# A change to a kernel

A Trainium2 kernel in Tile. Each change is traced through the code before it is run; then its result is given, and at the end why.

## The inputs

From the reference program:

~~~python
D_MODEL = 1024
BATCH = 1
SEQ = 512
DEPTH = 2
A_HEADS = 16
A_KV_HEADS = 4
A_HEAD_DIM = 64
A_REP = A_HEADS // A_KV_HEADS
IDX_HEADS = 8
IDX_DIM = 64
IDX_TOPK_MAX = 256
Q_BLOCK = 128
A_Q = A_HEADS * A_HEAD_DIM
A_KV = A_KV_HEADS * A_HEAD_DIM
A_IN = A_Q + 2 * A_KV + IDX_HEADS * IDX_DIM + IDX_DIM + IDX_HEADS
A_SPLITS = (A_Q, A_Q + A_KV, A_Q + 2 * A_KV, A_Q + 2 * A_KV + IDX_HEADS * IDX_DIM,
            A_Q + 2 * A_KV + IDX_HEADS * IDX_DIM + IDX_DIM)
B_HEADS = 4
B_DK = D_MODEL // 2 // B_HEADS
B_DV = D_MODEL // B_HEADS
B_GATE_RANK = 16
B_GATE_TAU = 16.0
B_CHUNK = 64
B_QK = B_HEADS * B_DK
B_V = B_HEADS * B_DV
B_IN = 2 * B_QK + 2 * B_V + B_GATE_RANK
B_SPLITS = (B_QK, 2 * B_QK, 2 * B_QK + B_V, 2 * B_QK + 2 * B_V)
D_FF = 4 * D_MODEL
ROPE_THETA = 500000.0
ROT_DIM = A_HEAD_DIM // 4
LN_EPS = 1e-5
RMS_EPS = 1e-6
DN_ALPHA = (2 * DEPTH) ** 0.25
DN_BETA = (8 * DEPTH) ** -0.25
N_A_LAYERS = (DEPTH + 1) // 2
N_B_LAYERS = DEPTH // 2
DEPTH_2 = 1
def setup_inputs(seed=0):
    out = dict(first_inputs(seed))
    for name, value in second_inputs(seed + 1).items():
        if name != "x":
            out[name + "_2"] = value
    return out
def setup_inputs(seed=0):
    import zlib
    import numpy as np
    out = dict(_drawn_inputs(seed))
    spreads = {}
    factors = {'b_b_a': 5.668,
     'b_g_norm': 8.0,
     'norm_mix_g_2': 8.0,
     'q_norm_g_2': 8.0,
     'k_norm_g_2': 8.0,
     'conv_b_2': 200.0,
     'mlstm_norm_g_2': 31.79,
     'norm_ffn_g_2': 11.503,
     'final_norm_g_2': 22.954}
    for name, (base, spread) in spreads.items():
        noise = np.random.default_rng([zlib.crc32(name.encode()), seed]).standard_normal(out[name].shape)
        drawn = base * np.exp(spread * noise) if base else spread * noise
        out[name] = jnp.asarray(drawn.astype(out[name].dtype))
    for name, factor in factors.items():
        out[name] = (out[name] * factor).astype(out[name].dtype)
    return out
~~~

## The kernel

This version passes the check below. Parts that the changes do not touch are left out, as marked.

~~~python
from contextlib import ExitStack, contextmanager
import numpy as np
import concourse.bass as bass
import concourse.tile as tile
from concourse import mybir
from concourse.masks import make_identity
from concourse._compat import with_exitstack
F32 = mybir.dt.float32
F32R = mybir.dt.float32r
I32 = mybir.dt.int32
AF = mybir.ActivationFunctionType
ALU = mybir.AluOpType
AX = mybir.AxisListType
PSUM = bass.MemoryType.PSUM
P = 128
S = 512
NT = S // P
D = 1024
KB = D // P
ALPHA = 4.0 ** 0.25
NEG = -1.0e30
TAKEN = -3.0e38
TWO_PI = 2.0 * np.pi
class Net:
    def __init__(self, ctx, tc, ins, out):
        self.tc, self.nc, self.ins, self.out = tc, tc.nc, ins, out
        nc = self.nc
        self.cp = ctx.enter_context(tc.tile_pool(name="cp", bufs=1))
        self.wp = ctx.enter_context(tc.tile_pool(name="wp", bufs=2))
        self.sp = ctx.enter_context(tc.tile_pool(name="sp", bufs=4))
        self.pp = ctx.enter_context(tc.tile_pool(name="pp", bufs=2, space=PSUM))
        self.xt = self.cp.tile([P, NT, D], F32, name="x_tok")
        self.xh = self.cp.tile([P, KB, S], F32R, name="xT_hi")
        self.xl = self.cp.tile([P, KB, S], F32R, name="xT_lo")
        self.ident = self.cp.tile([P, P], F32, name="ident")
# ... lines 36 to 43 left out
        was = self.tc.cur_priority
# ... lines 45 to 54 left out
    def mm(self, ps, lt, rt, first, last):
        self.nc.tensor.matmul(ps, lt, rt, start=first, stop=last)
    def mm3(self, ps, lh, ll, rh, rl, first, last):
        self.mm(ps, lh, rh, first, False)
        self.mm(ps, lh, rl, False, False)
        self.mm(ps, ll, rh, False, last)
    def lo(self, out, x, hi, eng=None):
        (eng or self.nc.vector).tensor_tensor(out, x, hi.bitcast(F32), op=ALU.subtract)
    def hi(self, out, x):
        self.nc.scalar.activation(out, x, AF.Copy)
    def split(self, hi, lo, x):
        self.hi(hi, x)
        self.lo(lo, x, hi)
    def bank(self, tag="t", dt=F32):
        return self.pp.tile([P, 512], dt, tag=tag, bufs={"a": 3, "t": 2, "s": 2, "o": 1}[tag], name="ps_" + tag)
    def wraw(self, srcs, kb, n, name="w"):
        with self.urgent():
            raw = self.wp.tile([P, 2048], F32, tag="raw", name=name + "r")[:, : kb * n]
            rv = raw.rearrange("p (k n) -> p k n", k=kb)
            for psl, ap in srcs:
                self.nc.sync.dma_start(rv[psl], ap)
        return raw, rv
    def wsplit(self, raw, kb, n, name="w", pieces=2):
        with self.urgent():
            wh = self.wp.tile([P, 2048], F32R, tag="wh", name=name + "h")[:, : kb * n]
            wl = self.wp.tile([P, 2048], F32R, tag="wl", name=name + "l")[:, : kb * n]
            step = -(-kb // pieces)
            for i, k0 in enumerate(range(0, kb, step)):
                sl = slice(k0 * n, min(kb, k0 + step) * n)
                self.hi(wh[:, sl], raw[:, sl])
                self.lo(wl[:, sl], raw[:, sl], wh[:, sl], self.nc.gpsimd if (i % 2 == 0) == self.pool_first else self.nc.vector)
        return (wh.rearrange("p (k n) -> p k n", k=kb), wl.rearrange("p (k n) -> p k n", k=kb))
    def wchunk(self, w, r0, kb, c0, n):
# ... lines 88 to 94 stand in the diff
        for t0 in ([tiles] if nck == 1 else [[t] for t in tiles] if serial else [tiles[i : i + 2] for i in range(0, len(tiles), 2)]):
            ps = {}
            for ci in range(nck):
                if ci not in got:
                    got[ci] = chunks[ci]()
                wh, wl, ks = got[ci]
                for t in t0:
                    if ci == 0:
                        ps[t] = self.bank("a")
                    for j, k in enumerate(ks):
                        ts = slice(t * P, (t + 1) * P)
                        self.mm3(ps[t][:, :n], ah(k)[:, ts], al(k)[:, ts], wh[:, j, :], wl[:, j, :],
# ... lines 107 to 112 stand in the diff
        def mk(i):
            return lambda: (*self.wchunk(w, r0 + i * 512, 4, c0, n), list(range(4 * i, 4 * i + 4)))
        return [mk(i) for i in range(kb // 4)]
    def proj_feat(self, w, c0, nblk, evac, late=False):
        xh, xl = self.xh, self.xl
        for b0 in range(0, nblk, 2):
            nb = min(2, nblk - b0)
            wh, wl = self.wchunk(w, 0, KB, c0 + b0 * P, nb * P)
            pss = [self.bank("a") for _ in range(nb)]
            parts = [slice(0, 3 * P), slice(3 * P, S)] if late and b0 == 0 else [slice(0, S)]
            for pi, part in enumerate(parts):
                for b in range(nb):
                    for k in range(KB):
                        sl = slice(b * P, (b + 1) * P)
                        self.mm3(pss[b][:, part], wh[:, k, sl], wl[:, k, sl], xh[:, k, part], xl[:, k, part],
# ... lines 128 to 139 stand in the diff
    def proj_narrow(self, wt, n):
        xh, xl = self.xh, self.xl
        wh, wl = wt
        ps = self.bank("a")
        for k in range(KB):
            self.mm3(ps[:n], wh[:, k, :], wl[:, k, :], xh[:, k, :], xl[:, k, :], k == 0, k == KB - 1)
        return ps
    def transpose_half(self, src, oh, ol, t, half, scale=None, shift=None):
        ps = self.bank()
        for j in range(4):
            self.nc.tensor.transpose(ps[:, j * P : (j + 1) * P], src[:, j * P : (j + 1) * P], self.ident)
        pv = ps.rearrange("p (k n) -> p k n", k=4)
        sl = (slice(None), slice(4 * half, 4 * half + 4), slice(t * P, (t + 1) * P))
        self.split(oh[sl], ol[sl], pv)
    def bcast_row(self, dst, row):
        self.nc.sync.dma_start(dst, row.unsqueeze(0).to_broadcast([P, row.shape[0]]))
    def ln_stats(self, src, st, h):
        self.nc.vector.bn_stats(st[:, h, :], src[:, h * 512 : (h + 1) * 512])
    def ln_tile(self, src, st, t, g, b, parts=True):
# ... lines 159 to 162 left out
        nc.scalar.activation(sd, mv[:, 1:2], AF.Sqrt, bias=self.const(1e-5), scale=1.0)
        rs = sp.tile([P, 1], F32, name="rs")
        nc.vector.reciprocal(rs, sd)
        for h in range(2):
            sl = slice(h * 512, (h + 1) * 512)
            x = self.xt[:, t, sl]
# ... lines 169 to 172 left out
def rotary_tables(net, pool, positions, inv):
# ... lines 174 to 176 left out
    pr = pool.tile([NT, P], F32, name="pos_r")
    nc.vector.tensor_copy(pr, pi)
    pt = net.bank("s")
# ... lines 180 to 213 left out
def rotate(net, pool, src, H, t, cc, ss):
# ... lines 215 to 217 left out
    nc.vector.tensor_tensor(a, src[:, :, 0:16], cc[:, t, :].unsqueeze(1).to_broadcast([P, H, 16]), op=ALU.mult)
    nc.vector.tensor_tensor(b[:, :, 0:8], src[:, :, 8:16], ss[:, t, 0:8].unsqueeze(1).to_broadcast([P, H, 8]), op=ALU.mult)
    nc.vector.tensor_tensor(b[:, :, 8:16], src[:, :, 0:8], ss[:, t, 8:16].unsqueeze(1).to_broadcast([P, H, 8]), op=ALU.mult)
    nc.vector.tensor_tensor(a, a, b, op=ALU.add)
    return a
def split_rot(net, pool, src, rot, hi, lo, scale=None):
    nc = net.nc
    for sl, x in ((slice(16, 64), src[:, :, 16:64]), (slice(0, 16), rot)):
        if scale is None:
            net.split(hi[:, :, sl], lo[:, :, sl], x)
        else:
            nc.scalar.activation(hi[:, :, sl], x, AF.Copy, scale=scale)
            nc.vector.scalar_tensor_tensor(lo[:, :, sl], x, scale, hi[:, :, sl].bitcast(F32), op0=ALU.mult, op1=ALU.subtract)
def transpose_stack(net, st, n, dst_of):
    nc = net.nc
    for j0 in range(0, n, 4):
        m = min(4, n - j0)
        ps = net.bank("t", F32R)
        for j in range(m):
# ... lines 237 to 278 stand in the diff
    xk = net.xk()
    with tc.tile_pool(name="da", bufs=1) as da:
        caus = da.tile([P, P], F32, name="caus")
# ... lines 282 to 299 stand in the diff
                    rot = rotate(net, dr, v8, 8, t, cc, ss)
                    st = dr.tile([P, 8, 2, 64], F32R, tag="st", name="hst")
                    split_rot(net, dr, v8, rot, st[:, :, 0, :], st[:, :, 1, :], scale)
                    sv = st.rearrange("p h a d -> p h (a d)")
                    transpose_stack(net, sv, 8, lambda j0, m: dst[:, h0 + j0 : h0 + j0 + m, (t - tofs) * P : (t - tofs + 1) * P])
# ... lines 305 to 311 stand in the diff
                nc.tensor.transpose(pt[:, :72], nar[:, t * P : (t + 1) * P], net.ident[:72, :72])
                nc.vector.tensor_scalar(iws[:, t, :], pt[:, 64:72], float(np.float32(8.0 ** -0.5)), None, op0=ALU.mult)
                kv = pt[:, 0:64].unsqueeze(1)
                rot = rotate(net, dr, kv, 1, t, cc, ss)
                st = dr.tile([P, 4, 64], F32R, name="ikst")
                split_rot(net, dr, kv, rot, st[:, 0:1, :], st[:, 2:3, :])
                nc.gpsimd.tensor_copy(st[:, 1, :], st[:, 0, :])
                nc.gpsimd.tensor_copy(st[:, 3, :], st[:, 2, :])
                pr = net.bank("t", F32R)
                sv = st.rearrange("p (a b) d -> p a (b d)", a=2)
# ... lines 322 to 328 stand in the diff
                scs[t] = sc
                for h in range(8):
                    ps = net.bank("s")
# ... lines 332 to 338 stand in the diff
                    else:
                        nc.vector.scalar_tensor_tensor(sc, rl, iws[:, t, h : h + 1], sc, op0=ALU.mult, op1=ALU.add)
                nc.vector.tensor_tensor(sc[:, W - P : W], sc[:, W - P : W], caus, op=ALU.subtract)
            def ev_kv(t, ps):
                v8 = ps.rearrange("p (h d) -> p h d", h=8)
                kv = v8[:, 0:4, :]
                rot = rotate(net, dr, kv, 4, t, cc, ss)
                st = dr.tile([P, 2, 4, 2, 64], F32R, tag="st", name="kst")
                split_rot(net, dr, kv, rot, st[:, 0, :, 0, :], st[:, 1, :, 0, :])
                nc.gpsimd.tensor_copy(st[:, 0, :, 1, :], st[:, 0, :, 0, :])
                nc.gpsimd.tensor_copy(st[:, 1, :, 1, :], st[:, 1, :, 0, :])
                tsl = slice(t * P, (t + 1) * P)
                for a, dst in ((0, kTh), (1, kTl)):
                    transpose_stack(net, st[:, a].rearrange("p h a d -> p h (a d)"), 4,
# ... lines 353 to 382 stand in the diff
        acc = op.tile([P, NT, D], F32, name="acc")
# ... lines 384 to 400 stand in the diff
    with tc.tile_pool(name="ml", bufs=1) as mp:
        g, b = load_ln(net, mp, I["ln_mlp_g"][i], I["ln_mlp_b"][i])
        acc = mp.tile([P, NT, D], F32, name="acc")
        st = mp.tile([P, NT, 2, 6], F32, name="st")
        hh = mp.tile([P, 8, S], F32R, name="hh")
        hl = mp.tile([P, 8, S], F32R, name="hl")
        NC = 4
        for c in range(NC):
            def ev_up(j, ps):
# ... lines 410 to 412 left out
                net.split(hh[:, j, :], hl[:, j, :], r)
            net.proj_feat(w_up, c * 1024, 8, ev_up, late=c == 0)
            for n in range(2):
                sl = slice(n * 512, (n + 1) * 512)
                def ev(t, ps):
                    if c == 0:
                        nc.vector.scalar_tensor_tensor(acc[:, t, sl], net.xt[:, t, sl], ALPHA, ps, op0=ALU.mult, op1=ALU.add)
                    else:
                        nc.vector.tensor_tensor(acc[:, t, sl], acc[:, t, sl], ps, op=ALU.add)
                    if c == NC - 1:
                        net.ln_stats(acc[:, t, :], st[:, t], n)
                        if n == 1:
                            net.ln_tile(acc[:, t, :], st[:, t], t, g, b, parts)
                            if after is not None:
                                after(t)
                net.proj_tok(lambda k: hh[:, k, :], lambda k: hl[:, k, :], net.wtok(w_dn, n * 512, 512, r0=c * 1024), 512, ev,
                             serial=c == NC - 1 and n == 1)
# ... lines 430 to 432 left out
def layer_b(net):
    nc, tc, I = net.nc, net.tc, net.ins
    w_in, w_o = I["b_w_in"][0], I["b_w_o"][0]
    xh, xl = net.xh, net.xl
    H, DV, C = 4, 256, P
    NCH = S // C
    with tc.tile_pool(name="gb", bufs=1) as gb, tc.tile_pool(name="gt", bufs=2) as gt:
# ... lines 440 to 446 left out
        qT = gb.tile([P, H, S], F32, name="gqT")
# ... lines 448 to 452 left out
        wnar = net.load_narrow(gb, w_in, 3072, 16)
        net.proj_feat(w_in, 0, 4, ev_q, late=True)
# ... lines 455 to 457 left out
        al = gt.tile([32, S], F32, tag="x", name="al")
        nc.gpsimd.memset(al, 1.0)
        ps = net.proj_narrow(wnar, 16)
# ... lines 461 to 505 left out
        for dst, c0 in ((r, 2048), (v, 1024)):
# ... lines 507 to 516 left out
        for c in range(NCH):
# ... lines 518 to 524 left out
            if c < NCH - 1:
# ... lines 526 to 530 left out
                pt = net.bank("t")
# ... lines 532 to 538 left out
            for hp in range(2):
                ps = net.bank("s")
                po.append(ps)
                for hh in range(2):
# ... lines 543 to 548 left out
                    nc.scalar.activation(y[:, h * DV : (h + 1) * DV], o, AF.Square, accum_out=ssq[:, h : h + 1])
            if c < NCH - 1:
                for hp in range(2):
                    ps = net.bank("a")
                    for hh in range(2):
# ... lines 554 to 557 left out
                            nc.vector.tensor_copy(st[h], o)
                        else:
                            nc.vector.scalar_tensor_tensor(st[h], st[h], el[:, h : h + 1], o, op0=ALU.mult, op1=ALU.add)
            sd = gt.tile([P, H], F32, name="sdv")
            nc.scalar.activation(sd, ssq, AF.Sqrt, scale=1.0 / DV, bias=net.const(1e-6))
            nc.vector.reciprocal(sd, sd)
            for h in range(H):
                es = slice(h * DV, (h + 1) * DV)
                nc.vector.scalar_tensor_tensor(y[:, es], po[h // 2][:, (h % 2) * DV : (h % 2 + 1) * DV], sd[:, h : h + 1],
# ... lines 567 to 574 stand in the diff
    have = {}
    def piece(cg, pool):
        if not have:
            cd = have["cd"] = pool.tile([P, KB], F32, name="cond")
            nc.sync.dma_start(cd, I["c_2"][0].rearrange("(k p) -> p k", p=P))
            nc.scalar.activation(cd, cd, AF.Silu)
            ones = have["ones"] = pool.tile([P, 1], F32R, name="ones1")
            nc.vector.tensor_copy(ones, net.const(1.0))
        cd, ones = have["cd"], have["ones"]
        acc = pool.tile([P, D], F32, name="mod_acc")
        for k in range(KB):
            raw = pool.tile([P, D], F32, name="mod_raw", bufs=3)
            nc.sync.dma_start(raw, w[k * P : (k + 1) * P, cg * D : (cg + 1) * D])
            if k == 0:
                nc.vector.tensor_scalar(acc, raw, cd[:, 0:1], None, op0=ALU.mult)
            else:
                nc.vector.scalar_tensor_tensor(acc, raw, cd[:, k : k + 1], acc, op0=ALU.mult, op1=ALU.add)
        ah = pool.tile([P, D], F32R, name="mod_h")
        al = pool.tile([P, D], F32R, name="mod_l")
        net.hi(ah, acc)
        net.lo(al, acc, ah)
# ... lines 596 to 598 left out
        for n in range(2):
            sl = slice(n * 512, (n + 1) * 512)
            ps = net.bank("s")
            net.mm(ps[0:1, :], ones, ah[:, sl], True, False)
            net.mm(ps[0:1, :], ones, al[:, sl], False, True)
# ... lines 604 to 623 left out
    nc.scalar.activation(sd, sd, AF.Sqrt, bias=net.const(1e-6), scale=1.0 / D)
# ... lines 625 to 627 left out
def rms_mod(net, pool, t, a, b, sq=None):
# ... lines 629 to 636 left out
        sl = slice(h * 512, (h + 1) * 512)
# ... lines 638 to 640 left out
def head_rms(net, pool, x, H, d, name, tag="hsq", bufs=2):
# ... lines 642 to 646 left out
    nc.scalar.activation(ss, ss, AF.Sqrt, bias=net.const(1e-6), scale=1.0 / d)
    nc.vector.reciprocal(ss, ss)
    return ss
def second(net):
    nc, tc, I = net.nc, net.tc, net.ins
    xh, xl = net.xh, net.xl
    w_in, w_out = I["w_in_2"][0], I["w_out_2"][0]
    H = 4
    xk = net.xk()
    with tc.tile_pool(name="sm", bufs=1) as sm:
# ... lines 657 to 661 left out
        oah = sm.tile([P, 4, S], F32R, name="oah")
        oal = sm.tile([P, 4, S], F32R, name="oal")
        cw = sm.tile([P, 48], F32, name="cw")
        with tc.tile_pool(name="sa", bufs=1) as sa:
            qT = sa.tile([P, 8, S], F32R, name="aqT")
            kTh = sa.tile([P, 2, S], F32R, name="akTh")
            kTl = sa.tile([P, 2, S], F32R, name="akTl")
            v = sa.tile([P, NT, 2, 64], F32, name="av")
            with tc.tile_pool(name="sr", bufs=2) as sr:
# ... lines 671 to 673 left out
                wnar = net.load_narrow(sr, w_in, 2816, 16)
                def rope(x, Hn, t, cg, sg):
                    rs = head_rms(net, sr, x, Hn, 64, f"a{Hn}", tag="xr", bufs=3)
                    v3 = lambda tl: tl[:, : Hn * 64].rearrange("p (h d) -> p h d", h=Hn)
                    raw = v3(sr.tile([P, 512], F32, tag="xr", name="xr", bufs=3))
# ... lines 679 to 692 left out
                def ev_q(t, ps):
# ... lines 694 to 697 left out
                    transpose_stack(net, st.rearrange("p h a d -> p h (a d)"), 8,
                                    lambda j0, m: qT[:, j0 : j0 + m, t * P : (t + 1) * P])
                net.proj_tok(*xk, net.wtok(w_in, 0, 512), 512, ev_q)
                def ev_kv(t, ps):
                    xn = rope(ps[:, 0:128], 2, t, tabs["ck"], tabs["sk"])
                    st = sr.tile([P, 2, 2, 2, 64], F32R, tag="st", name="kst", bufs=1)
                    net.split(st[:, 0, :, 0, :], st[:, 1, :, 0, :], xn)
                    nc.gpsimd.tensor_copy(st[:, 0, :, 1, :], st[:, 0, :, 0, :])
                    nc.gpsimd.tensor_copy(st[:, 1, :, 1, :], st[:, 1, :, 0, :])
                    tsl = slice(t * P, (t + 1) * P)
                    for i, dst in ((0, kTh), (1, kTl)):
                        transpose_stack(net, st[:, i].rearrange("p h a d -> p h (a d)"), 2,
                                        lambda j0, m: dst[:, j0 : j0 + m, tsl])
                    nc.scalar.activation(v[:, t].rearrange("p g d -> p (g d)"), ps[:, 128:256], AF.Copy)
                net.proj_tok(*xk, net.wtok(w_in, 512, 256), 256, ev_kv)
                ps = net.proj_narrow(wnar, 16)
# ... lines 714 to 716 left out
                nc.scalar.activation(gr, ps[:16], AF.Identity, bias=gb, scale=1.0)
                pt = net.bank("t")
                for t in range(NT):
                    nc.tensor.transpose(pt[:, t * 16 : (t + 1) * 16], gr[:, t * P : (t + 1) * P], net.ident[:16, :16])
                nc.vector.tensor_copy(gates, pt[:, :64].rearrange("p (t g) -> p t g", t=NT))
                cw48 = sr.tile([48, P], F32, name="cw48", bufs=1)
                nc.sync.dma_start(cw48[0:40, :], I["conv_w_2"][0].rearrange("k (b p) -> (k b) p", p=P))
                nc.sync.dma_start(cw48[40:48, :], I["conv_b_2"][0].rearrange("(b p) -> b p", p=P))
                pc = net.bank("t")
                nc.tensor.transpose(pc[:, :48], cw48, net.ident[:48, :48])
                nc.vector.tensor_copy(cw, pc[:, :48])
# ... lines 728 to 734 stand in the diff
                for k in (0, 1, 3, 4):
                    sh = k - 2
                    o = slice(max(0, -sh), S - max(0, sh))
                    i = slice(max(0, sh), S - max(0, -sh))
                    nc.vector.scalar_tensor_tensor(y[:, o], ps[:, i], cw[:, k * 8 + j : k * 8 + j + 1], y[:, o],
                                                   op0=ALU.mult, op1=ALU.add)
            for j in (0, 4, 2, 6):
                net.proj_feat(w_in, 768 + j * P, 2, lambda b, ps: ev_conv(j + b, ps))
            net.proj_tok(*xk, net.wtok(w_in, 2304, 512), 512,
                         lambda t, ps: nc.scalar.activation(og[:, t, :], ps, AF.Copy))
        mlstm(net, qk, v1, og, prep)
        mix_out(net, w_out, oah, oal)
    ffn(net)
def axial_tables(net, pool):
# ... lines 749 to 754 left out
    for n, g in (("q", I["q_norm_g_2"]), ("k", I["k_norm_g_2"])):
# ... lines 756 to 761 left out
        for nm, tab, gg in (("c", c, gt), ("s", s, gs.rearrange("p a b d -> p (a b d)"))):
            o = pool.tile([P, NT, 64], F32, name="tab" + nm + n, bufs=1)
# ... lines 764 to 766 left out
def mlstm_prep(net, mb, gates):
    nc, tc, I = net.nc, net.tc, net.ins
    H = 4
# ... lines 770 to 776 left out
    rl = mb.tile([36, S], F32R, name="rowl")
    with tc.tile_pool(name="mp", bufs=1) as mp:
# ... lines 779 to 790 left out
        nc.scalar.activation(ab, ab, AF.Exp, scale=-1.0)
        nc.scalar.activation(ab, ab, AF.Ln, bias=net.const(1.0))
# ... lines 793 to 799 left out
        for d in range(2):
            rows = []
            for nm, src in (("f", lf), ("i", li)):
                pr = net.bank("s")
# ... lines 804 to 817 left out
            pt = net.bank("t")
# ... lines 819 to 844 left out
def mlstm(net, qk, v1, og, prep):
    nc, tc, I = net.nc, net.tc, net.ins
    H = 4
    cm, sel, em, bd, bo, rh, rl = prep
    with tc.tile_pool(name="mb", bufs=1) as mb, tc.tile_pool(name="mt", bufs=2) as mt:
# ... lines 850 to 858 left out
        for h in range(H):
# ... lines 860 to 866 left out
            for d in range(2):
                pr = net.bank("t")
# ... lines 869 to 873 left out
                acc = [net.bank("a") for _ in range(2)]
                den = mt.tile([P, NT], F32, name="den")
                ws = []
                for a in range(NT):
# ... lines 878 to 885 left out
                    al = slice(bs[0] * P, (bs[-1] + 1) * P)
                    nc.vector.tensor_tensor(w[:, al], w[:, al], ss[a][:, al], op=ALU.mult)
                    ws.append(w)
                for b in range(NT):
                    as_ = list(range(0, b + 1)) if d == 0 else list(range(b, NT))
                    o = acc[b // 2][:, (b % 2) * 256 : (b % 2) * 256 + 129]
                    for n, a in enumerate(as_):
                        nc.tensor.matmul(o, ws[a][:, b * P : (b + 1) * P], v1[:, a, h, 0:129], start=n == 0, stop=n == len(as_) - 1)
                for q in range(2):
                    nc.scalar.activation(den[:, 2 * q : 2 * q + 2], acc[q].rearrange("p (a b) -> p a b", a=2)[:, :, 128], AF.Abs)
                nc.vector.tensor_tensor(den, den, em[:, d, :, h], op=ALU.max)
                nc.vector.reciprocal(den, den)
                for b in range(NT):
                    o = acc[b // 2][:, (b % 2) * 256 : (b % 2) * 256 + 128]
                    if d == 0:
                        nc.scalar.activation(hacc[:, b, h, :], o, AF.Identity, scale=den[:, b : b + 1])
                    else:
                        nc.vector.scalar_tensor_tensor(hacc[:, b, h, :], o, den[:, b : b + 1], hacc[:, b, h, :], op0=ALU.mult, op1=ALU.add)
        for t in range(NT):
            hv = hacc[:, t].rearrange("p h d -> p (h d)")
            rs = head_rms(net, mt, hv, H, P, "m")
            nc.vector.tensor_tensor(hacc[:, t], hacc[:, t], rs.unsqueeze(2).to_broadcast([P, H, P]), op=ALU.mult)
            nc.vector.tensor_tensor(hv, hv, og[:, t, :], op=ALU.mult)
            net.transpose_half(hv, net.xh, net.xl, t, 1)
def mix_out(net, w_out, oah, oal):
    nc, tc, I = net.nc, net.tc, net.ins
    with tc.tile_pool(name="mo", bufs=1) as mo:
        g1 = mo.tile([P, D], F32, name="g1")
        net.bcast_row(g1, net.mod[2])
        a, b = load_mod(net, mo, 4, 3)
# ... lines 916 to 927 stand in the diff
                nc.vector.tensor_tensor(net.xt[:, t, sl], net.xt[:, t, sl], tmp, op=ALU.add)
                rms_half(net, mo, sq[:, t, :], net.xt[:, t, :], c)
# ... lines 930 to 936 stand in the diff
    with tc.tile_pool(name="ff", bufs=1) as fp:
        g2 = fp.tile([P, D], F32, name="g2")
        gf = fp.tile([P, D], F32, name="gf")
        net.bcast_row(g2, net.mod[5])
        net.bcast_row(gf, I["final_norm_g_2"])
        acc = fp.tile([P, NT, D], F32, name="acc")
        hh = fp.tile([P, 8, S], F32R, name="hh")
        hl = fp.tile([P, 8, S], F32R, name="hl")
        sq = fp.tile([P, NT, 2], F32, name="fsq")
        groups = [(0, 8), (8, 8), (16, 6)]
        for gi, (b0, nb) in enumerate(groups):
            for j0 in range(0, nb, 2):
# ... lines 949 to 953 left out
                def ev_u(j, ps):
                    s = sg[j]
                    nc.vector.tensor_tensor(s, s, ps, op=ALU.mult)
                    net.split(hh[:, j0 + j, :], hl[:, j0 + j, :], s)
                net.proj_feat(wg, (b0 + j0) * P, 2, ev_g, late=gi == 0 and j0 == 0)
                net.proj_feat(wu, (b0 + j0) * P, 2, ev_u)
            last = gi == len(groups) - 1
            for n in range(2):
                sl = slice(n * 512, (n + 1) * 512)
                def chunk(k0, kb):
                    return lambda: (*net.wchunk(wd, (b0 + k0) * P, kb, n * 512, 512), list(range(k0, k0 + kb)))
                chunks = [chunk(k0, min(4, nb - k0)) for k0 in range(0, nb, 4)]
                def ev(t, ps):
                    o, x = acc[:, t, sl], net.xt[:, t, sl]
                    if gi == 0:
                        nc.scalar.activation(o, ps, AF.Copy)
                    elif not last:
                        nc.vector.tensor_tensor(o, o, ps, op=ALU.add)
                        nc.gpsimd.tensor_tensor(o, o, g2[:, sl], op=ALU.mult)
                        nc.gpsimd.tensor_tensor(x, x, o, op=ALU.add)
                    else:
                        nc.vector.tensor_tensor(o, ps, g2[:, sl], op=ALU.mult)
                        nc.vector.tensor_tensor(x, x, o, op=ALU.add)
                        nc.scalar.activation(o, x, AF.Square, accum_out=sq[:, t, n : n + 1])
                        if n == 1:
                            rs = rms_rstd(net, sq[:, t, :])
                            for q in range(2):
                                qs = slice(q * 512, (q + 1) * 512)
                                nc.vector.scalar_tensor_tensor(net.xt[:, t, qs], net.xt[:, t, qs], rs, gf[:, qs], op0=ALU.mult, op1=ALU.mult)
                                nc.sync.dma_start(net.out[0, t * P : (t + 1) * P, qs], net.xt[:, t, qs])
                net.proj_tok(lambda k: hh[:, k, :], lambda k: hl[:, k, :], chunks, 512, ev, serial=last and n == 1)
def load_x(net, src, w=None):
# ... lines 986 to 988 left out
    with net.urgent():
        if w is not None:
            raw = net.wp.tile([P, 2048], F32, tag="raw", name="wr")
# ... lines 992 to 1040 left out
def tile_net(ctx: ExitStack, tc: tile.TileContext, ins, out, first=0, last=4):
    net = Net(ctx, tc, ins, out)
    dp = ctx.enter_context(tc.tile_pool(name="dr_mod", bufs=1, space=bass.MemoryType.DRAM))
    net.mod = dp.tile([6, D], F32, name="mod")
    fw = load_x(net, ins["x"][0], ins["a_w_in"][0][0:512, 1536:2048] if first == 0 else None)
    if first == 4:
        with tc.tile_pool(name="ada", bufs=1) as ap:
# ... lines 1048 to 1052 left out
    for s in range(first, last + 1):
# ... lines 1054 to 1061 left out
        elif s == 3:
            with tc.tile_pool(name="s0", bufs=1) as s0:
# ... lines 1064 to 1073 left out
def kernel(**inputs):
# ... lines 1075 to 1077 left out
    arrays, args = {}, {}
    data = {n: np.ascontiguousarray(inputs[n]) for n in _INS}
    data.update(shape_constants())
    for name, a in data.items():
        arrays[f"in_{name}_dram"] = a
        args[name] = nc.dram_tensor(f"in_{name}_dram", a.shape, mybir.dt.from_np(a.dtype), kind="ExternalInput").ap()
# ... lines 1084 to 1088 left out
~~~

## The check

Each version is built for the chip and then run in the instruction-level simulator with its race detector on. The run must end, and the outputs must be finite and agree with the reference within bounds. A version can fail by a data race, a semaphore race, a deadlock, NaN or inf, wrong values, a read of memory that it has not written, or a refusal by the build. The simulator fills memory that was never written with NaN and refuses most reads of bytes that still belong to an earlier tile. Tile gives a tile its slot at its first write; tiles of one tag take their slots in the order in which the code first writes them, while other ready work may be reordered; a deadlock over slots is found when the kernel is built.

## Change 1, to the kernel above

~~~diff
--- before.py
+++ after.py
@@ -88,7 +88,10 @@
         src = w[r0 : r0 + kb * P, c0 : c0 + n].rearrange("(k p) n -> p k n", p=P)
         raw, _ = self.wraw([(slice(0, P), src)], kb, n)
         return self.wsplit(raw, kb, n)
-    def proj_tok(self, ah, al, chunks, n, evac, tiles=range(NT), serial=False):
+    def proj_tok(self, *args, **kw):
+        for _ in self.proj_steps(*args, **kw):
+            pass
+    def proj_steps(self, ah, al, chunks, n, evac, tiles=range(NT), serial=False):
         tiles = list(tiles)
         nck = len(chunks)
         got = {}
@@ -107,6 +110,7 @@
                                  ci == 0 and j == 0, ci == nck - 1 and j == len(ks) - 1)
                     if ci == nck - 1:
                         evac(t, ps[t][:, :n])
+            yield
     def xk(self):
         return lambda k: self.xh[:, k, :], lambda k: self.xl[:, k, :]
     def wtok(self, w, c0, n, r0=0, kb=KB):
@@ -128,12 +132,12 @@
                                  k == 0, k == KB - 1)
                     if pi == len(parts) - 1:
                         evac(b0 + b, pss[b])
-    def load_narrow(self, pool, w, c0, n):
+    def load_narrow(self, pool, w, c0, n, tag=None, bufs=1):
         with self.urgent():
-            raw = pool.tile([P, KB * n], F32, name="nr", bufs=1)
+            tl = lambda nm, dt: pool.tile([P, KB * n], dt, tag=tag or nm, name=nm, bufs=bufs)
+            raw = tl("nr", F32)
             self.nc.gpsimd.dma_start(raw.rearrange("p (k n) -> p k n", k=KB), w[:, c0 : c0 + n].rearrange("(k p) n -> p k n", p=P))
-            wh = pool.tile([P, KB * n], F32R, name="nh", bufs=1)
-            wl = pool.tile([P, KB * n], F32R, name="nl", bufs=1)
+            wh, wl = tl("nh", F32R), tl("nl", F32R)
             self.hi(wh, raw)
             self.lo(wl, raw, wh, self.nc.gpsimd)
         return wh.rearrange("p (k n) -> p k n", k=KB), wl.rearrange("p (k n) -> p k n", k=KB)
@@ -237,42 +241,39 @@
             nc.tensor.transpose(ps[:, j * P : (j + 1) * P], st[:, j0 + j, :], net.identr)
         v = ps[:, : m * P].bitcast(F32).rearrange("p (j n) -> p j n", j=m)
         nc.scalar.activation(dst_of(j0, m), v, AF.Copy)
-def softmax_pv(net, pool, t, W, nkb, qT, kTh, kTl, v, groups, rep, bias, oh, ol, kofs, otag, stags, ptb):
+def softmax_pv(net, pool, t, W, nkb, qT, kTh, kTl, v, heads, bias, oh, ol, half):
     nc = net.nc
     tsl = slice(t * P, (t + 1) * P)
-    pso = net.bank(otag)
-    for gi, g in enumerate(groups):
-        pt = pool.tile([P, NT, rep, P], F32, name="pt", bufs=ptb)
-        for r in range(rep):
-            h = g * rep + r
-            ps = net.bank(stags[h % len(stags)])
-            net.mm(ps[:, :W], qT[:, h, tsl], kTh[:, g, :W], True, False)
-            net.mm(ps[:, :W], qT[:, h, tsl], kTl[:, g, :W], False, True)
-            mn = pool.tile([P, 1], F32, name="mn", bufs=4)
-            pr = pool.tile([P, 512], F32, name="prob", bufs=4)
-            if bias is not None:
-                nc.vector.tensor_tensor_reduce(pr[:, :W], ps[:, :W], bias, 1.0, 3.0e38, ALU.add, ALU.min, mn)
-                src = pr[:, :W]
-            else:
-                nc.vector.tensor_reduce(mn, ps[:, :W], axis=AX.X, op=ALU.min)
-                src = ps[:, :W]
-            sm = pool.tile([P, 1], F32, name="sum", bufs=4)
-            nc.scalar.activation(pr[:, :W], src, AF.Exp, bias=mn, scale=-1.0, accum_out=sm)
-            rc = pool.tile([P, 1], F32, name="rcp", bufs=4)
-            nc.vector.reciprocal(rc, sm)
-            nc.gpsimd.tensor_tensor(pr[:, :W], pr[:, :W], rc.to_broadcast([P, W]), op=ALU.mult)
-            pst = net.bank("t")
-            for kb in range(nkb):
-                nc.tensor.transpose(pst[:, kb * P : (kb + 1) * P], pr[:, kb * P : (kb + 1) * P], net.ident)
-            ptv = pst[:, : nkb * P].rearrange("p (k n) -> p k n", k=nkb)
-            if r % 2 == 0:
-                nc.vector.tensor_copy(pt[:, :nkb, r, :], ptv)
-            else:
-                nc.scalar.activation(pt[:, :nkb, r, :], ptv, AF.Copy)
+    pso = net.bank("o")
+    sm = pool.tile([P, 8], F32, name="sum", bufs=2)
+    for r, (h, g) in enumerate(heads):
+        ps = net.bank("s")
+        net.mm(ps[:, :W], qT[:, h, tsl], kTh[:, g, :W], True, False)
+        net.mm(ps[:, :W], qT[:, h, tsl], kTl[:, g, :W], False, True)
+        mn = pool.tile([P, 1], F32, name="mn", bufs=4)
+        pr = pool.tile([P, 512], F32, name="prob", bufs=4)
+        if bias is not None:
+            nc.vector.tensor_tensor_reduce(pr[:, :W], ps[:, :W], bias, 1.0, 3.0e38, ALU.add, ALU.min, mn)
+            src = pr[:, :W]
+        else:
+            nc.vector.tensor_reduce(mn, ps[:, :W], axis=AX.X, op=ALU.min)
+            src = ps[:, :W]
+        nc.scalar.activation(pr[:, :W], src, AF.Exp, bias=mn, scale=-1.0, accum_out=sm[:, r : r + 1])
+        pst = net.bank("t")
         for kb in range(nkb):
-            net.mm(pso[gi * 64 : gi * 64 + 64, :], v[:, kb, g, :], pt[:, kb].rearrange("p r n -> p (r n)"), kb == 0, kb == nkb - 1)
-    pv = pso.rearrange("p (r n) -> p r n", r=rep)
-    net.split(oh[:, kofs : kofs + rep, tsl], ol[:, kofs : kofs + rep, tsl], pv)
+            nc.tensor.transpose(pst[:, kb * P : (kb + 1) * P], pr[:, kb * P : (kb + 1) * P], net.ident)
+        pt = pool.tile([P, 576], F32, tag="pt", name="pt", bufs=3)
+        if r % 2 == 0:
+            nc.vector.tensor_copy(pt[:, :W], pst[:, :W])
+        else:
+            nc.scalar.activation(pt[:, :W], pst[:, :W], AF.Copy)
+        for kb in range(nkb):
+            net.mm(pso[:, r * 64 : r * 64 + 64], pt[:, kb * P : (kb + 1) * P], v[:, kb, g, :], kb == 0, kb == nkb - 1)
+    rc = pool.tile([P, 8], F32, name="rcp", bufs=2)
+    nc.vector.reciprocal(rc, sm)
+    y = pool.tile([P, 8, 64], F32, name="yat", bufs=2)
+    nc.vector.tensor_tensor(y, pso.rearrange("p (h d) -> p h d", h=8), rc.unsqueeze(2).to_broadcast([P, 8, 64]), op=ALU.mult)
+    net.transpose_half(y.rearrange("p h d -> p (h d)"), oh, ol, t, half)
 def layer_a(net, first):
     nc, tc, I = net.nc, net.tc, net.ins
     w_in, w_o = I["a_w_in"][0], I["a_w_o"][0]
@@ -282,18 +283,17 @@
         nc.gpsimd.memset(caus, 0.0)
         nc.gpsimd.affine_select(out=caus, in_=caus, compare_op=ALU.is_ge, fill=-NEG, base=0,
                                 pattern=[[-1, P]], channel_multiplier=1)
-        bias = [caus] + [da.tile([P, (t + 1) * P], F32, name=f"bias{t}") for t in range(1, NT)]
         kTh = da.tile([P, 4, S], F32R, name="kTh")
         kTl = da.tile([P, 4, S], F32R, name="kTl")
         v = da.tile([P, NT, 4, 64], F32, name="v")
-        qT = da.tile([P, 16, S], F32R, name="qT")
+        qT = [da.tile([P, 8, S], F32R, name=f"qT{c}") for c in range(2)]
         with tc.tile_pool(name="di", bufs=1) as di, tc.tile_pool(name="dr", bufs=2) as dr:
             cc, ss = rotary_tables(net, di, I["positions"], I["inv_a"])
-            iqT = di.tile([P, 8, 3 * P], F32R, name="iqT")
-            ikh = di.tile([P, S], F32R, name="ikh")
-            ikl = di.tile([P, S], F32R, name="ikl")
+            iq = da.tile([P, 8 * S], F32R, tag="iq", name="iq")
+            iqT = iq[:, : 24 * P].rearrange("p (h n) -> p h n", h=8)
+            ikh, ikl = iq[:, 24 * P : 28 * P], iq[:, 28 * P :]
             iws = di.tile([P, NT, 8], F32, name="iws")
-            wnar = net.load_narrow(di, w_in, 2048, 72)
+            wnar = net.load_narrow(di, w_in, 2048, 72, "pt", 3)
             def ev_heads(dst, tofs, h0, scale):
                 def f(t, ps):
                     v8 = ps.rearrange("p (h d) -> p h d", h=8)
@@ -305,7 +305,7 @@
                 return f
             net.proj_tok(*xk, [lambda: (*first, [0, 1, 2, 3]), net.wtok(w_in, 1536, 512)[1]], 512, ev_heads(iqT, 1, 0, None), tiles=range(1, NT))
             ps = net.proj_narrow(wnar, 72)
-            nar = dr.tile([P, S], F32, tag="rl", name="nar")[:72]
+            nar = di.tile([P, S], F32, tag="prob", name="nar", bufs=4)[:72]
             nc.vector.tensor_copy(nar, ps[:72])
             for t in range(NT):
                 pt = net.bank("t")
@@ -322,7 +322,7 @@
                 for a, dst in ((0, ikh), (1, ikl)):
                     nc.tensor.transpose(pr[:, a * P : (a + 1) * P], sv[:, a, :], net.identr)
                     nc.scalar.activation(dst[:, t * P : (t + 1) * P], pr[:, a * P : (a + 1) * P].bitcast(F32), AF.Copy)
-            scs = {}
+            scs, bias = {}, {0: caus}
             for t in range(1, NT):
                 W = (t + 1) * P
                 sc = di.tile([P, S], F32, name=f"sc{t}")[:, :W]
@@ -332,7 +332,7 @@
                     q = iqT[:, h, (t - 1) * P : t * P]
                     net.mm(ps[:, :W], q, ikh[:, :W], True, False)
                     net.mm(ps[:, :W], q, ikl[:, :W], False, True)
-                    rl = dr.tile([P, S], F32, tag="rl", name="rl")[:, :W]
+                    rl = di.tile([P, S], F32, tag="prob", name="rl", bufs=4)[:, :W]
                     nc.scalar.activation(rl, ps[:, :W], AF.Relu, scale=0.125)
                     if h == 0:
                         nc.vector.tensor_scalar(sc, rl, iws[:, t, 0:1], None, op0=ALU.mult)
@@ -353,30 +353,51 @@
                                     lambda j0, m: dst[:, j0 : j0 + m, tsl])
                 nc.scalar.activation(v[:, t], v8[:, 4:8, :], AF.Copy)
             net.proj_tok(*xk, net.wtok(w_in, 1024, 512), 512, ev_kv)
-            for c in range(2):
-                net.proj_tok(*xk, net.wtok(w_in, c * 512, 512), 512, ev_heads(qT, 0, c * 8, -0.125))
-            for t in range(1, NT):
+            def attend(t, gp, oh, ol, half):
+                softmax_pv(net, di, t, (t + 1) * P, t + 1, qT[gp], kTh, kTl, v, [(r, 2 * gp + r // 4) for r in range(8)],
+                           bias[t], oh, ol, half)
+            def best(t):
                 sc = scs[t]
                 for rnd in range(16):
                     m8 = dr.tile([P, 8], F32, name=f"m8_{t}")
                     nc.vector.max(m8, sc)
                     nc.vector.match_replace(sc, m8, sc, TAKEN)
-                nc.vector.tensor_scalar(bias[t], sc, TAKEN, -NEG, op0=ALU.not_equal, op1=ALU.mult)
-        with tc.tile_pool(name="dp", bufs=1) as dp:
-            for t in range(NT):
-                for gp in range(2):
-                    softmax_pv(net, dp, t, (t + 1) * P, t + 1, qT, kTh, kTl, v, (2 * gp, 2 * gp + 1), 4,
-                               bias[t], net.xh, net.xl, 4 * gp, "a", "sos", 3)
-    out_ln(net, 0, lambda gp: [
-        (slice(64 * b, 64 * b + 64), lambda c0, n, b=b, gp=gp: w_o[gp * 512 + b * 256 : gp * 512 + b * 256 + 256, c0 : c0 + n]
-         .rearrange("(r d) n -> d r n", d=64)) for b in range(2)])
+                nc.vector.tensor_scalar(sc, sc, TAKEN, -NEG, op0=ALU.not_equal, op1=ALU.mult)
+                bias[t] = sc
+            oa = da.tile([P, 2, 4, S], F32R, tag="iq", name="oa")
+            net.proj_tok(*xk, net.wtok(w_in, 0, 512), 512, ev_heads(qT[0], 0, 0, -0.125))
+            attend(0, 0, oa[:, 0], oa[:, 1], 0)
+            for t in range(1, NT):
+                best(t)
+            step = net.proj_steps(*xk, net.wtok(w_in, 512, 512), 512, ev_heads(qT[1], 0, 0, -0.125))
+            attend(1, 0, oa[:, 0], oa[:, 1], 0)
+            next(step)
+            attend(2, 0, oa[:, 0], oa[:, 1], 0)
+            for _ in step:
+                pass
+            attend(3, 0, oa[:, 0], oa[:, 1], 0)
+            part = out_part(net, w_o, lambda k: oa[:, 0, k, :], lambda k: oa[:, 1, k, :])
+            attend(0, 1, net.xh, net.xl, 1)
+            attend(1, 1, net.xh, net.xl, 1)
+            next(part)
+            attend(2, 1, net.xh, net.xl, 1)
+            for _ in part:
+                pass
+            attend(3, 1, net.xh, net.xl, 1)
+    out_ln(net, 0, w_o, True)
 def load_ln(net, pool, g, b):
     gt = pool.tile([P, D], F32, name="ln_g")
     bt = pool.tile([P, D], F32, name="ln_b")
     net.bcast_row(gt, g)
     net.bcast_row(bt, b)
     return gt, bt
-def out_ln(net, i, rows):
+def out_part(net, w_o, ah, al):
+    for c in range(2):
+        sl = slice(c * 512, (c + 1) * 512)
+        def ev(t, ps):
+            net.nc.vector.scalar_tensor_tensor(net.xt[:, t, sl], net.xt[:, t, sl], ALPHA, ps, op0=ALU.mult, op1=ALU.add)
+        yield from net.proj_steps(ah, al, [lambda: (*net.wchunk(w_o, 0, 4, c * 512, 512), list(range(4)))], 512, ev)
+def out_ln(net, i, w_o, half=False):
     nc, tc, I = net.nc, net.tc, net.ins
     with tc.tile_pool(name="ol", bufs=1) as op:
         g, b = load_ln(net, op, I["ln_mix_g"][i], I["ln_mix_b"][i])
@@ -384,17 +405,14 @@
         st = op.tile([P, NT, 2, 6], F32, name="st")
         for c in range(2):
             def mk(gp):
-                def f():
-                    raw, _ = net.wraw([(psl, fn(c * 512, 512)) for psl, fn in rows(gp)], 4, 512)
-                    return (*net.wsplit(raw, 4, 512), list(range(4 * gp, 4 * gp + 4)))
-                return f
+                return lambda: (*net.wchunk(w_o, gp * 512, 4, c * 512, 512), list(range(4 * gp, 4 * gp + 4)))
             def ev(t, ps):
                 sl = slice(c * 512, (c + 1) * 512)
-                nc.vector.scalar_tensor_tensor(acc[:, t, sl], net.xt[:, t, sl], ALPHA, ps, op0=ALU.mult, op1=ALU.add)
+                nc.vector.scalar_tensor_tensor(acc[:, t, sl], net.xt[:, t, sl], 1.0 if half else ALPHA, ps, op0=ALU.mult, op1=ALU.add)
                 net.ln_stats(acc[:, t, :], st[:, t], c)
                 if c == 1:
                     net.ln_tile(acc[:, t, :], st[:, t], t, g, b)
-            net.proj_tok(*net.xk(), [mk(0), mk(1)], 512, ev, serial=True)
+            net.proj_tok(*net.xk(), [mk(1)] if half else [mk(0), mk(1)], 512, ev, serial=True)
 def mlp(net, i, extra=None, parts=True, after=None):
     nc, tc, I = net.nc, net.tc, net.ins
     w_up, w_dn = I["mlp_w_up"][i], I["mlp_w_down"][i]
@@ -567,8 +585,7 @@
                                                r[:, c, es], op0=ALU.mult, op1=ALU.mult)
             for hf in range(2):
                 net.transpose_half(y[:, hf * 512 : (hf + 1) * 512], xh, xl, c, hf)
-    out_ln(net, 1, lambda gp: [
-        (slice(0, P), lambda c0, n, gp=gp: w_o[gp * 512 : gp * 512 + 512, c0 : c0 + n].rearrange("(k p) n -> p k n", p=P))])
+    out_ln(net, 1, w_o)
 def ada(net):
     nc, I = net.nc, net.ins
     w = I["w_ada_2"][0]
@@ -728,7 +745,7 @@
             prep = mlstm_prep(net, sm, gates)
             with tc.tile_pool(name="sp2", bufs=1) as sp2:
                 for t in range(NT):
-                    softmax_pv(net, sp2, t, S, NT, qT, kTh, kTl, v, (0, 1), 4, None, oah, oal, 0, "o", "s", 2)
+                    softmax_pv(net, sp2, t, S, NT, qT, kTh, kTl, v, [(r, r // 4) for r in range(8)], None, oah, oal, 0)
             def ev_conv(j, ps):
                 y = qk[:, j, :]
                 nc.scalar.activation(y, ps, AF.Identity, bias=cw[:, 40 + j : 41 + j], scale=cw[:, 16 + j : 17 + j])
@@ -916,12 +933,8 @@
         sq = mo.tile([P, NT, 2], F32, name="msq")
         for c in range(2):
             sl = slice(c * 512, (c + 1) * 512)
-            def ch0():
-                raw, _ = net.wraw([(slice(64 * g, 64 * g + 64), w_out[g * 256 : g * 256 + 256, sl].rearrange("(r d) n -> d r n", d=64))
-                                   for g in range(2)], 4, 512)
-                return (*net.wsplit(raw, 4, 512), list(range(4)))
-            def ch1():
-                return (*net.wchunk(w_out, 512, 4, c * 512, 512), list(range(4, 8)))
+            def mk(i):
+                return lambda: (*net.wchunk(w_out, i * 512, 4, c * 512, 512), list(range(4 * i, 4 * i + 4)))
             def ev(t, ps):
                 tmp = mo.tile([P, 512], F32, name="mtmp", bufs=2)
                 nc.vector.tensor_tensor(tmp, ps, g1[:, sl], op=ALU.mult)
@@ -930,7 +943,7 @@
                 if c == 1:
                     rms_mod(net, mo, t, a, b, sq[:, t, :])
             net.proj_tok(lambda k: oah[:, k, :] if k < 4 else net.xh[:, k, :], lambda k: oal[:, k, :] if k < 4 else net.xl[:, k, :],
-                         [ch0, ch1], 512, ev, serial=True)
+                         [mk(0), mk(1)], 512, ev, serial=True)
 def ffn(net):
     nc, tc, I = net.nc, net.tc, net.ins
     wg, wu, wd = I["w_gate_2"][0], I["w_up_2"][0], I["w_down_2"][0]
~~~

### Trace

1. Hunks in order.
 - `proj_tok` becomes a wrapper that drains the new generator `proj_steps`, which yields once per tile group.
 - `load_narrow` takes `tag` and `bufs`.
 - `softmax_pv` is rewritten: one "o" bank, `sum`/`rcp` of [P,8], `pt` of [P,576] in 3 slots, PV with tokens on partitions, late normalisation, then `transpose_half`.
 - `layer_a`: the bias tiles go, `qT` is split in two, `iq` holds iqT/ikh/ikl, `oa` shares tag "iq", `nar`/`rl` share tag "prob", and attention is interleaved with projections.
 - `out_part` is new, and `out_ln` gets `half`.
 - `layer_b`, `second` and `mix_out` are adapted to the new signatures and row order.

2. Generator. With two chunks and four tiles the groups are [0,1] and [2,3]. `next(step)` loads both chunks (wh and wl have 2 slots each), runs tiles 0 and 1, calls `evac` and yields. Could something take a weight slot during the pause? Only `attend(2, 0, ...)` is emitted there, and it touches no `wp` tile. The two "a" banks of the group are evacuated before `yield`. Every generator is drained by `for _ in step` or `for _ in part`.

3. `out_part`. With one chunk the group is `[tiles]`, four tiles. Does this need four "a" banks at once against 3 slots? In the loop, `ps[t] = self.bank("a")`, the matmuls and `evac(t, ...)` all happen inside one t, because ci=0 is also nck-1. Banks rotate freely. The closures read `c` and `sl`, but the generator is suspended inside the matching `c`, so c=0 finishes before c becomes 1.

4. `load_narrow`. For n=72, KB*n is 576 elements, 2304 bytes. raw, wh and wl take the three "pt" slots in first-write order. The attention `pt` is also [P,576] with bufs=3. Its first write waits for the release of the narrow tile whose slot it takes, which comes at the latest after `proj_narrow`, emitted long before any `attend`. No cycle arises. Other callers get `tag=nm`, bufs=1, as before.

5. Scores. `qT[gp][:, h, tsl]` uses h=r in 0..7 and g=2*gp+r//4. For gp=1, r=5: head 13, group 3 = 13//4. Correct. `ev_heads(qT[1], 0, 0, ...)` writes columns 0..7 from w_in 512..1023, heads 8..15. Tiles 0 and 1 of qT[1] come in the first step and 2 and 3 in the rest, both before `attend(0, 1, ...)`.

6. Softmax. q is scaled by -0.125, `mn` is the minimum, and Exp with scale -1 gives values at most 1, with a sum of at least 1. Each `accum_out=sm[:, r : r + 1]` fills one column; all eight are written before `nc.vector.reciprocal(rc, sm)`. Dropping the early multiply and dividing after PV is algebraically equal.

7. PV shapes. lhsT is `pt[:, kb*P:(kb+1)*P]`, keys by queries; rhs is `v[:, kb, g, :]`, keys by 64. The output is 128 queries by 64 columns at r*64, so r=7 ends at 512, exactly one bank. `pt` is written over :W with W=nkb*P, for example 128 at t=0 and 512 at t=3. Both operands are F32 in SBUF.

8. Does `start=kb == 0` for head r destroy head r-1 in the same bank? The Trainium skill's PSUM page says the first flag clears has_written bits over the bank, not data. Head r-1 has received its last kb by then, and matmuls complete in program order. The groups are sequential on disjoint columns, so nothing is lost. The read of `pso` comes after all eight and covers 512 written columns.

9. "o" has one slot. The next attend's first PV matmul waits for the `y` multiply of the previous one, which needs that bank and `rc`. The following transposes use "t", whose slots are freed by copies that do not depend on "o". No deadlock. The multiply has one PSUM operand and one SBUF operand, legal on VectorE.

10. Output layout. Column r*64+d of `y` transposes to block k=r//2, partition (r%2)*64+d. `transpose_half` writes slice(4*half, 4*half+4). For `oa[:, 0]` with half=0 this is 0..3 of 4; for xh with half=1 it is 4..7. Weight rows gp*512+k*128+p match. `out_part` reads w_o rows 0..511 with oa; `out_ln` with `[mk(1)]` reads rows 512..1023 with ks 4..7. One chunk makes `ci == 0 and j == 0` the start and j=3 the stop.

11. Residual. `out_part` sets xt = ALPHA*xt + part for both column halves; `out_ln` then adds with 1.0. ALPHA is applied once. Is xt consumed before both halves land? `ln_tile` runs only at c=1, after both acc halves have been read from xt.

12. Overwriting xh. `attend(0, 1, net.xh, ...)` writes blocks 4..7 while projections have read all blocks. The last reader is the second half of `step`, emitted earlier and drained. Tile tracks the write-after-read. `part` reads oa, not xh.

13. "iq" tag, one slot in `da`. iqT takes 24*P=3072 columns, ikh 3072..3583, ikl 3584..4095; the total 4096 equals `oa`'s 2*4*512. The last readers of iq are the score matmuls for t=3, emitted before `oa` is first written in `attend(0, 0, ...)`. None depends on attention. The contents of oa are complete for all t before `part` starts, since `attend(3, 0, ...)` precedes it.

14. Bias. `tensor_scalar(sc, sc, TAKEN, -NEG, ...)` is in place. Could a 2-port mode corrupt it? Source and destination are the same elements, so neither port overwrites data the other has yet to read. `bias[t]` for t=1..3 is set by `best(t)` before `attend(1, 0, ...)`; bias[0] is caus. Each sc has width W.

15. "prob": nar, rl and pr are each 512 F32 with bufs=4. Each dies before the fourth successor needs its slot, and no holder waits on a later one.

16. Space in layer_a, known bytes. xt/xh/xl 49152, identities 1024, wp 49152; da 512+8192+8192+4096+32768+16384=70144; di sc 6144, prob 8192, pt 6912, yat 4096, small about 400; dr st 8192, ikst 2048, rotate about 2048, m8 192. The sum is about 208,000 of about 212,800. The rotary tables, constants and `sp` are partly left out, so the total cannot be closed; pos_i/pos_r and cc/ss take about 1.5 KiB and the rest looks like small [P,4,8] tiles. It fits narrowly if so.

17. `second`. The `sp2` pt shrinks from 16 KiB to 6.75 KiB. heads (r, r//4) covers 8 heads over 2 groups. oah blocks 0..3 now have natural order, and `mk(0)` reads w_out rows 0..511 in natural order. `mk(1)` matches xh blocks 4..7 as before. `layer_b` has the same rows and ALPHA.

18. Weighing. No data, slot or layout fault was found. The riskiest new access is `oa` on the bytes of iqT/ikh/ikl, closed by the score loop being emitted wholly before oa's first write, with one tag slot. The remaining doubt is the layer_a space total, of which some lines are unseen. The forecast is that the version will pass.

Verdict before the run: it passes the check (chance of passing: 85 in 100).

### Result

The version passed the check.

## Why change 1 passed

A near version was refused by the build:

~~~text
ValueError: Not enough space for pool "di" with 39.3125 kb per partition, max_allocated=0 in MemoryType.SB. There was 37.25 kb per partition left
  Pool allocated at kernel.py:291
  line 1099, in kernel: tile_net(tc, args, out)
~~~

From that version to this one:

~~~diff
--- before.py
+++ after.py
@@ -133,10 +133,10 @@
                     if pi == len(parts) - 1:
                         evac(b0 + b, pss[b])
-    def load_narrow(self, pool, w, c0, n):
+    def load_narrow(self, pool, w, c0, n, tag=None, bufs=1):
         with self.urgent():
-            raw = pool.tile([P, KB * n], F32, name="nr", bufs=1)
+            tl = lambda nm, dt: pool.tile([P, KB * n], dt, tag=tag or nm, name=nm, bufs=bufs)
+            raw = tl("nr", F32)
             self.nc.gpsimd.dma_start(raw.rearrange("p (k n) -> p k n", k=KB), w[:, c0 : c0 + n].rearrange("(k p) n -> p k n", p=P))
-            wh = pool.tile([P, KB * n], F32R, name="nh", bufs=1)
-            wl = pool.tile([P, KB * n], F32R, name="nl", bufs=1)
+            wh, wl = tl("nh", F32R), tl("nl", F32R)
             self.hi(wh, raw)
             self.lo(wl, raw, wh, self.nc.gpsimd)
@@ -263,5 +263,5 @@
         for kb in range(nkb):
             nc.tensor.transpose(pst[:, kb * P : (kb + 1) * P], pr[:, kb * P : (kb + 1) * P], net.ident)
-        pt = pool.tile([P, 512], F32, name="pt", bufs=4)
+        pt = pool.tile([P, 576], F32, tag="pt", name="pt", bufs=3)
         if r % 2 == 0:
             nc.vector.tensor_copy(pt[:, :W], pst[:, :W])
@@ -284,5 +284,4 @@
         nc.gpsimd.affine_select(out=caus, in_=caus, compare_op=ALU.is_ge, fill=-NEG, base=0,
                                 pattern=[[-1, P]], channel_multiplier=1)
-        bias = [caus] + [da.tile([P, (t + 1) * P], F32, name=f"bias{t}") for t in range(1, NT)]
         kTh = da.tile([P, 4, S], F32R, name="kTh")
         kTl = da.tile([P, 4, S], F32R, name="kTl")
@@ -291,9 +290,9 @@
         with tc.tile_pool(name="di", bufs=1) as di, tc.tile_pool(name="dr", bufs=2) as dr:
             cc, ss = rotary_tables(net, di, I["positions"], I["inv_a"])
-            iqT = da.tile([P, 8 * S], F32R, tag="iq", name="iqT")[:, : 24 * P].rearrange("p (h n) -> p h n", h=8)
-            ikh = di.tile([P, S], F32R, name="ikh")
-            ikl = di.tile([P, S], F32R, name="ikl")
+            iq = da.tile([P, 8 * S], F32R, tag="iq", name="iq")
+            iqT = iq[:, : 24 * P].rearrange("p (h n) -> p h n", h=8)
+            ikh, ikl = iq[:, 24 * P : 28 * P], iq[:, 28 * P :]
             iws = di.tile([P, NT, 8], F32, name="iws")
-            wnar = net.load_narrow(di, w_in, 2048, 72)
+            wnar = net.load_narrow(di, w_in, 2048, 72, "pt", 3)
             def ev_heads(dst, tofs, h0, scale):
                 def f(t, ps):
@@ -307,5 +306,5 @@
             net.proj_tok(*xk, [lambda: (*first, [0, 1, 2, 3]), net.wtok(w_in, 1536, 512)[1]], 512, ev_heads(iqT, 1, 0, None), tiles=range(1, NT))
             ps = net.proj_narrow(wnar, 72)
-            nar = dr.tile([P, S], F32, tag="rl", name="nar")[:72]
+            nar = di.tile([P, S], F32, tag="prob", name="nar", bufs=4)[:72]
             nc.vector.tensor_copy(nar, ps[:72])
             for t in range(NT):
@@ -324,5 +323,5 @@
                     nc.tensor.transpose(pr[:, a * P : (a + 1) * P], sv[:, a, :], net.identr)
                     nc.scalar.activation(dst[:, t * P : (t + 1) * P], pr[:, a * P : (a + 1) * P].bitcast(F32), AF.Copy)
-            scs = {}
+            scs, bias = {}, {0: caus}
             for t in range(1, NT):
                 W = (t + 1) * P
@@ -334,5 +333,5 @@
                     net.mm(ps[:, :W], q, ikh[:, :W], True, False)
                     net.mm(ps[:, :W], q, ikl[:, :W], False, True)
-                    rl = dr.tile([P, S], F32, tag="rl", name="rl")[:, :W]
+                    rl = di.tile([P, S], F32, tag="prob", name="rl", bufs=4)[:, :W]
                     nc.scalar.activation(rl, ps[:, :W], AF.Relu, scale=0.125)
                     if h == 0:
@@ -364,5 +363,6 @@
                     nc.vector.max(m8, sc)
                     nc.vector.match_replace(sc, m8, sc, TAKEN)
-                nc.vector.tensor_scalar(bias[t], sc, TAKEN, -NEG, op0=ALU.not_equal, op1=ALU.mult)
+                nc.vector.tensor_scalar(sc, sc, TAKEN, -NEG, op0=ALU.not_equal, op1=ALU.mult)
+                bias[t] = sc
             oa = da.tile([P, 2, 4, S], F32R, tag="iq", name="oa")
             net.proj_tok(*xk, net.wtok(w_in, 0, 512), 512, ev_heads(qT[0], 0, 0, -0.125))
~~~

The tight place is SBUF space in `layer_a`: attention scratch now lives in `di`, beside the indexer's tiles. Pools must fit when the build lays them out; that rule comes from the message.

The near version asked 39.3125 KiB for `di` with 37.25 left. From there to here:
- `ikh`, `ikl` move into the spare columns of `iq`: minus 4 KiB.
- `load_narrow(di, w_in, 2048, 72, "pt", 3)` makes three 2304-byte weight tiles share the attention slots: minus 6.75.
- `pt` goes from 4 x 2048 to 3 x 2304 bytes: minus 8, plus 6.75.

That gives 27.3125 KiB. Dropping `bias1` to `bias3` from `da` frees 1024+1536+2048 = 4608 bytes, so 41.75 KiB is left and 14.4375 remains for `dr`. The `dr` tiles need about 12.2 KiB, with 2 KiB taken for the tiles of `rotate`, whose lines are left out; with the old `rl` pair of 4 KiB they would not fit, which is why `nar` and `rl` go to tag "prob" (not run separately).

Sharing is safe because lifetimes are disjoint in code order: `proj_narrow` precedes every attention `pt`, the t=3 score matmuls precede the first write of `oa`, and `bias[t] = sc` follows the last `match_replace`.

The trace in hindsight. The forecast was right. One clause is false: step 9 says that the copies that free the "t" slots do not depend on "o". `pt` has three slots, so from the fourth head of an `attend` on, the copy out of `pst` waits for an earlier head's PV matmul, and that matmul needs the "o" bank. The conclusion of step 9 stands, because the `y` multiply that frees the bank waits on nothing that comes later in the code. Step 16 decided the real risk: its figures add up to 207,696 bytes, and the message's figures put the unseen remainder near 3,000 bytes, leaving about 2.25 KiB. That step rested on left-out lines for the rotary tables, constants and `sp`; the clean build settles it. Steps 4, 13 and 15 closed the three shared tags, and step 14 the in-place bias; the pass agrees with each. Step 8's bank rule comes from the Trainium skill's PSUM page and agrees with the simulator run; no chip was run.

To carry over. When scratch tiles move into a pool that is open beside others, add up every pool open at that point in bytes, and for each tag shared to save space show that the last reader of the tile whose slot is taken over precedes the later tile's first write without depending on it.
